# A change to a kernel

A Trainium2 kernel in Tile. Each change is traced through the code before it is run; then its result is given, and at the end why.

## The inputs

From the reference program:

~~~python
D_MODEL = 2048
BATCH = 1
SEQ = 256
DEPTH = 1
DEC_BATCH = 8
DEC_SEQ = 4
PAST_LEN = 2048
PAGE_SIZE = 128
MIX_WIDTH = D_MODEL
POOL_WIDTH = MIX_WIDTH // 4
POOL_WINDOWS = (2, 4, 8, 16)
POOL_GROUPS = len(POOL_WINDOWS)
POOL_GROUP_DIM = POOL_WIDTH // POOL_GROUPS
POOL_BUF = max(POOL_WINDOWS) - 1
SSD_WIDTH = MIX_WIDTH - POOL_WIDTH
SSD_HEAD_DIM = 64
SSD_HEADS = SSD_WIDTH // SSD_HEAD_DIM
SSD_GROUPS = 4
SSD_HPG = SSD_HEADS // SSD_GROUPS
D_STATE = 128
SSD_CONV = 4
SSD_CHUNK = 128
XBC_WIDTH = SSD_WIDTH + 2 * SSD_GROUPS * D_STATE
IN_WIDTH = POOL_WIDTH + SSD_WIDTH + XBC_WIDTH + SSD_HEADS
D_FF = 128 * ((8 * D_MODEL // 3 + 127) // 128)
FFN_CONV = 3
EPS = 1e-6
kernel_name = 'hybrid_pool_ssd_convffn_adaln_step'
~~~

## The kernel

This version passes the check below. Parts that the changes do not touch are left out, as marked.

~~~python
from collections import deque
from contextlib import ExitStack, contextmanager, nullcontext
import numpy as np
import concourse.bacc as _bacc
import concourse.bass as bass
import concourse.tile as _tile
from concourse import mybir
from concourse._compat import with_exitstack
from concourse.bass_utils import run_bass_kernel_spmd as _run
F32 = mybir.dt.float32
F32R = mybir.dt.float32r
AF = mybir.ActivationFunctionType
ALU = mybir.AluOpType
PSUM = bass.MemoryType.PSUM
P = 128
D = 2048
KT = D // P
NP = 256
NB, NL = 8, 4
NS = NB * NL
N = NP + NS
NC9 = 1 + NB
FT = 43
DFF = FT * P
NH = 24
HG = 6
G6 = HG * 64
XT = 20
PERM = [t for g in range(4) for t in (3 * g, 3 * g + 1, 3 * g + 2, 12 + g, 16 + g)]
UEARLY = [3, 2]
ULATE = [1, 0]
ZEARLY = 2
ET = XT + len(UEARLY) + 3 * ZEARLY
EPS = 1e-6
WU = (14, 2, 2, 2, 6)
RAW0, RAW1, RAW2 = 8, 8, 1
SPLIT0, SPLIT1, SPLIT2 = 1, 2, 2
YK = 2
AQ = (4, 4, 4, 4, 4, 4)
BLOCKS = [((0, 1), (0, 28)), ((1, 1), (0, 16)), ((1, 3), (16, 28)), ((2, 2), (0, 16)),
          ((4, 4), (0, 28)), ((8, 4), (0, 28)), ((12, 4), (0, 28))]
VIS = ([14], [1, 9], [2, 6, 10], [4], [3, 9, 15, 20], [3, 9, 15, 20], [])
TP = 0.4
TV, TL = 2.0, 2.8
GB = 4
AY = 2
RA1, RA2, RB1, RB2, RB3 = 0.5, 0.4, 1.0, 1.0, 1.0
TA, ADA_OUT = 4, 4
TK = 4
GA = (2, 3)
XM = (0, 2, 5, 9)
SM0 = 10
YC = [(0, 1), (1, 1)] + [(m, 2) for m in range(2, KT, 2)]
HB = [(0, 3), (3, 3), (6, 2)]
KGROUPS = [(0, 1), (1, 1), (2, 2), (4, 4), (8, 4), (12, 4)]
MIXK = list(range(4, KT)) + UEARLY + ULATE
NZ = 12
TW = (5, 3)
FK = 3
DGROUPS = [(0, 15), (15, 14), (29, 14)]
RAWC = 1024
CW = 3 + NP + NB * 7
CV = CW - 3
DTW = 32 + 24
K_ID, K_S4, K_S2, V_N1, V_BADA = 0, 128, 129, 193, 209
NE = 305
V_N2, V_NF, V_CW, V_CB, V_SN, V_PS, V_FW, V_FB, V_D, V_DTB, V_AL = 0, 16, 32, 112, 132, 144, 148, 277, 320, 332, 333
K_TRI, K_BT4, K_BO4, K_SEL, K_MLO, K_MHI, K_BM4, K_RC = 334, 590, 718, 846, 878, 879, 880, 888
NV = 952
def _xbc_chunks(bi):
    (k0, gk), (a, b) = BLOCKS[bi]
    mper = RAWC // (gk * P)
    cuts = [a, *([4, 8] if bi == 0 else []), *range(a + (12 if bi == 0 else mper), b, mper), b]
    return [(list(range(k0, k0 + gk)), list(range(m, n))) for m, n in zip(cuts, cuts[1:])]
def _need_order():
# ... lines 76 to 78 left out
    for bi, ((_, gk), (a, b)) in enumerate(BLOCKS[:-1]):
        chunks = {ms[0]: ci for ci, (_, ms) in enumerate(_xbc_chunks(bi))}
        for i, m in enumerate(range(a, b)):
# ... lines 82 to 84 left out
            if i in VIS[bi]:
                gi, q = next(visits)
                need += [(t, ("ada", gi, q + j)) for j in range(AQ[gi])]
                t += TV
    assert next(visits, None) is None
    return [key for _, key in sorted(need, key=lambda e: e[0])]
class _Stream:
    def __init__(self):
        self.items = {}
        self.size = 0
        self.order = []
    def add(self, key, cols):
        self.items[key] = (self.size, cols)
        self.order.append(key)
        self.size += P * cols
def _halves(nk):
    return [(0, 8), (8, nk - 8)]
def _stream():
    s = _Stream()
    def tile(key, nk):
        for h, (_, n) in enumerate(_halves(nk)):
            s.add(key + (h,), n * P)
    for gi, (k0, gk) in enumerate(KGROUPS):
        per = RAWC // (256 * gk)
        for q in range(KT // per):
            s.add(("ada", gi, q), RAWC)
        if gi == len(KGROUPS) - 1:
            s.add(("dt",), KT * NH)
    for bi in range(len(BLOCKS)):
        for ci, (ks, ms) in enumerate(_xbc_chunks(bi)):
            s.add(("xbc", bi, ci), len(ks) * len(ms) * P)
    for m in list(range(4 + 3 * ZEARLY, 16)) + ULATE:
        tile(("uz", m), KT)
    for part in (3, 4, 2, 5):
        for k in range(KT):
            for h in range(2):
                s.add(("adap", part, k, h), RAWC)
    for m in range(16):
        tile(("out", m), KT)
    for k in range(KT):
        s.add(("upk", k), 2 * FK * P)
    for j in range(FK, FT):
        tile(("gate", j), KT)
        tile(("val", j), KT)
    for gi, (k0, nk) in enumerate(DGROUPS):
        for m in range(16):
            tile(("down", gi, m), nk)
    return s
_STREAM = _stream()
@with_exitstack
def kernel_body(ctx: ExitStack, tc, ins, outs):
    nc = tc.nc
    S = _STREAM
    wflat = ins["wflat"]
    kp = ctx.enter_context(tc.tile_pool(name="kp", bufs=1))
    pm = ctx.enter_context(tc.tile_pool(name="pm", bufs=3, space=PSUM))
    px = ctx.enter_context(tc.tile_pool(name="px", bufs=4, space=PSUM))
    pa = ctx.enter_context(tc.tile_pool(name="pa", bufs=1, space=PSUM))
    def shift(pool, nbytes):
        pool.tile([P, nbytes // 4], F32, name="shift")
    def aux(name):
        return px.tile([P, 512], F32, tag="aux", name=name)
    ct = kp.tile([P, KT, NC9], F32, tag="asb", name="ct")
    nc.sync.dma_start(ct, ins["c"])
    early = kp.tile([P, NE], F32, name="early")
    vec = kp.tile([P, NV], F32, name="vec")
# ... lines 151 to 155 left out
    ones = kp.tile([P, P], F32, name="ones")
    nc.vector.memset(ones, 1.0)
    epst = kp.tile([P, 1], F32, name="epst")
    nc.vector.memset(epst, EPS)
    warm = kp.tile([P, 1], F32, name="warm")
    s4 = kp.tile([P, 1], F32, name="s4")
# ... lines 162 to 164 left out
    ada = kp.tile([P, 6, KT, NC9], F32, name="ada")
    amul = kp.tile([P, 2, KT, NC9], F32, name="amul")
    bada = early[:, V_BADA:V_BADA + 96].rearrange("p (a k) -> p a k", a=6)
    sc_c = kp.tile([P, KT, 32], F32, name="sc_c")
    nc.vector.memset(sc_c, 0.0)
    nc.scalar.activation(sc_c[:, :, 0:NC9], ct, AF.Silu)
    @contextmanager
    def in_order(*engines):
        traced = nc.cur_bb.bb.instructions
        n0 = len(traced)
        yield
        prev = {}
        for i in list(traced[n0:]):
            if i.engine in engines:
                if i.engine in prev:
                    tc.add_manual_dep(i, prev[i.engine].name, mybir.DependencyInfo(
                        mybir.DependencyClass.NoSync, mybir.DependencyReason.DATA), reason="in_order")
                prev[i.engine] = i
    wps = aux("warm")
    def warm_pe(n, rhs=None):
        for _ in range(n):
            nc.tensor.matmul(wps[:, :P], ones, ones if rhs is None else rhs, start=True, stop=True)
    xhi = [None]
    xlo = [None]
    def new_operand(name):
        xhi[0] = [kp.tile([P, N], F32R, tag="xhi", name=f"{name}h{k}", bufs=KT) for k in range(KT)]
        xlo[0] = [kp.tile([P, N], F32R, tag="xlo", name=f"{name}l{k}", bufs=KT) for k in range(KT)]
    def col_sums(ps, src, rhs, first, last):
        for c, a in enumerate((0, P, N - P)):
            nc.tensor.matmul(ps[:, c:c + 1], src[:, a:a + P], rhs, start=first and c == 0, stop=last,
                             skip_group_check=True)
    def rstd_of(ps, n, name, keep=True, mid=None, later=False):
        r3 = kp.tile([P, 3], F32, tag="r3", name="r3" + name)
# ... lines 198 to 201 left out
        pb = aux("pb" + name)
        for c, a in enumerate((0, P, N - P)):
            n0 = max(a, c * P)
            nc.tensor.matmul(pb[:, n0:a + P], r3[:, c:c + 1].to_broadcast([P, P]), ident[:, n0 - a:],
                             start=True, stop=True)
        if not keep:
            return pb[:, :N], None
        r = kp.tile([P, N], F32, tag="rstd", name=name)
        if later:
            return pb[:, :N], lambda: (nc.scalar.copy(r, pb[:, :N]), r)[1]
        nc.scalar.copy(r, pb[:, :N])
        return pb[:, :N], r
    wp = [None]
    def load(key):
        off, cols = S.items[key]
        t = wp[0].tile([P, RAWC], F32, tag="raw", name="raw_" + "_".join(map(str, key)))
        nc.sync.dma_start(t[:, :cols], wflat[off:off + P * cols].rearrange("(p n) -> p n", p=P))
        return t
# ... lines 220 to 222 left out
    def top_up():
        while queue and nloads[0] - min((n for n, _ in ahead.values()), default=nloads[0]) < RAW0 + RAW1:
            key = queue.popleft()
            ahead[key] = (nloads[0], load(key))
            nloads[0] += 1
    def fetch(key):
        return ahead.pop(key)[1]
    def split_steps(raw, a, n, name):
        hi = wp[0].tile([P, RAWC], F32R, tag="whi", name="whi_" + name)
        yield nc.scalar.copy(hi[:, :n], raw[:, a:a + n])
        lo = wp[0].tile([P, RAWC], F32R, tag="wlo", name="wlo_" + name)
        yield hi, lo, nc.vector.tensor_tensor(lo[:, :n], raw[:, a:a + n], hi[:, :n].bitcast(F32), ALU.subtract)
    def split(raw, a, n, name, urgent=True, pin=False):
        with tc.high_priority() if urgent else nullcontext():
            cast, (hi, lo, rest) = split_steps(raw, a, n, name)
        if pin:
            tc.keep_in_program_order(cast)
            tc.keep_in_program_order(rest)
        return hi, lo
    def mm3(ps, whi, wlo, c, bh, bl, first, last, n=P):
        w = slice(c * n, c * n + n)
        nc.tensor.matmul(ps, whi[:, w], bh, start=first, stop=False)
        nc.tensor.matmul(ps, whi[:, w], bl, start=False, stop=False)
        nc.tensor.matmul(ps, wlo[:, w], bh, start=False, stop=last)
    ready = {}
    def project_units(key, nk, opnd=None, order=None):
        name = "_".join(map(str, key))
        ps = pm.tile([P, 512], F32, tag="mm", name="mm_" + name)
        for h, (k0, n) in enumerate(_halves(nk)):
            hi, lo = ready.pop(key + (h,), None) or split(load(key + (h,)), 0, n * P, f"{name}_{h}")
            for i in range(n):
                k = k0 + i
                ko = order[k] if order else k
                bh, bl = (xhi[0][ko], xlo[0][ko]) if opnd is None else opnd(k)
                mm3(ps[:, :N], hi, lo, i, bh, bl, k == 0, k == nk - 1)
                if k % YK == YK - 1 or k == nk - 1:
                    yield ps
    def project(key, nk, opnd=None, order=None):
        for ps in project_units(key, nk, opnd, order):
            pass
        return ps
    def ada_mm(ps, raw, k, c0, nb, js):
        for j in js:
            c = c0 + (j - js[0]) * nb
            nc.tensor.matmul(ps[32 * j:32 * j + 32, :nb], sc_c[:, k, :], raw[:, c:c + nb],
                             start=(k == 0), stop=(k == KT - 1), tile_position=(0, 32 * j))
    def ada_sb(ps, nb, name, r=P):
        asb = kp.tile([P, 512], F32, tag="asb", name="asb_" + name)
        nc.scalar.copy(asb[0:r, :nb], ps[0:r, :nb])
        return asb
    def ada_tr(asb, nb, name, r=P):
        pt = aux("adat_" + name)
        for i in range(nb // P):
            nc.tensor.transpose(pt[:, i * r:(i + 1) * r], asb[0:r, i * P:(i + 1) * P], ident[0:r, 0:r])
        return pt
    def ada_scale(which, part, norm, k0, gk):
        nc.vector.scalar_tensor_tensor(
            out=amul[:, which, k0:k0 + gk, :], in0=ada[:, part, k0:k0 + gk, :], scalar=1.0,
            in1=norm[:, k0:k0 + gk].unsqueeze(2).to_broadcast([P, gk, NC9]),
            op0=ALU.add, op1=ALU.mult)
    def ada_group_units(gi):
        k0, gk = KGROUPS[gi]
        nj = min(2 * gk, 4)
        nb = 2 * gk * P // nj
        per = RAWC // (nj * nb)
        nq = KT // per
        ps = pa.tile([P, 512], F32, tag="ada", name=f"adag{gi}")
        kstep = 2 if gk == 1 else 1
        for q0 in range(0, nq, AQ[gi]):
            raws = [(q, fetch(("ada", gi, q)) if gi else load(("ada", gi, q)))
                    for q in range(q0, min(q0 + AQ[gi], nq))]
            order = [(q, raw, kk) for q, raw in (raws[::-1] if gi else raws) for kk in range(0, per, kstep)]
            for n, (q, raw, kk) in enumerate(order):
                if gi == 0 and kk == 0:
                    yield
                k = q * per + kk
                for j in range(nj if gk > 1 else 4):
                    if gk == 1:
                        ck, c = k + j // 2, kk * 256 + j * P
                    else:
                        ck, c = k, kk * nj * nb + j * nb
                    begun = gi > 0 and n + j > 0
                    with tc.high_priority() if begun else nullcontext():
                        i = nc.tensor.matmul(ps[32 * j:32 * j + 32, :nb], sc_c[:, ck, :], raw[:, c:c + nb],
                                             start=q0 + n == 0, stop=q0 + AQ[gi] >= nq and n + 1 == len(order),
                                             tile_position=(0, 32 * j))
                    if begun:
                        tc.keep_in_program_order(i)
            if gi and q0 + AQ[gi] < nq:
                yield
        r = 32 * nj
        if gk == 1:
            asb = ada_sb(ps, nb, f"g{gi}")
            if gi == 0:
                yield
            pt = aux(f"adat_g{gi}")
            nc.tensor.matmul(pt[:, :r], asb[:, :nb], early[:, K_S2:K_S2 + r], start=True, stop=True)
            if gi == 0:
                warm_pe(WU[4], asb[:, 0:P])
                yield
        else:
            pt = ada_tr(ada_sb(ps, nb, f"g{gi}", r), nb, f"g{gi}", r)
        for i in range(nb // P):
            o = ada[:, 0:2, k0:k0 + gk, :].rearrange("p a (b i) c -> p a b i c", b=nj // 2)[:, :, :, i, :]
            b = bada[:, 0:2, k0:k0 + gk].rearrange("p a (b i) -> p a b i", b=nj // 2)[:, :, :, i]
            src = pt[:, i * r:(i + 1) * r].rearrange("p (a b c) -> p a b c", a=2, b=nj // 2)[:, :, :, 0:NC9]
            nc.vector.tensor_tensor(o, src, b.unsqueeze(3).to_broadcast([P, 2, nj // 2, NC9]), ALU.add)
        ada_scale(0, 1, early[:, V_N1:V_N1 + KT], k0, gk)
    def ada_part_units(part, ay=1):
        ps = pa.tile([P, 512], F32, tag="ada", name=f"adap{part}")
        for k in range(KT):
            raws = [load(("adap", part, k, h)) for h in range(2)]
            for h in range(2):
                ada_mm(ps, raws[h], k, 0, 512, range(2 * h, 2 * h + 2))
            if k % ay == ay - 1:
                yield
        asb = ada_sb(ps, 512, f"p{part}")
        yield
        pt = ada_tr(asb, 512, f"p{part}")
        for i in range(4):
            o = ada[:, part].rearrange("p (j i) c -> p j i c", j=4)[:, :, i, :]
            b = bada[:, part].rearrange("p (j i) -> p j i", j=4)[:, :, i]
            src = pt[:, i * P:(i + 1) * P].rearrange("p (j c) -> p j c", j=4)[:, :, 0:NC9]
            nc.vector.tensor_tensor(o, src, b.unsqueeze(2).to_broadcast([P, 4, NC9]), ALU.add)
        if part == 4:
            ada_scale(1, 4, vec[:, V_N2:V_N2 + KT], 0, KT)
        yield
    def samp(ap):
        return ap.rearrange("p (b l) -> p b l", b=NB)
    def modulate(*args):
        for _ in modulate_steps(*args):
            pass
    def modulate_steps(xv, rstd, which, shp, k0, gk, name, eng=None, act=False):
        h = kp.tile([P, 4, N], F32, tag="hmod", name="h_" + name, bufs=2)
        hv = h[:, :gk, :]
        nc.vector.tensor_tensor(hv, xv,
                                rstd.unsqueeze(1).to_broadcast([P, gk, N]), ALU.mult)
        yield
        for i in range(gk):
            am, sh = amul[:, which, k0 + i, 0:1], ada[:, shp, k0 + i, 0:1]
            if act:
                nc.scalar.activation(h[:, i, 0:NP], h[:, i, 0:NP], AF.Identity, bias=sh, scale=am)
            else:
                nc.vector.tensor_scalar(h[:, i, 0:NP], h[:, i, 0:NP], am, sh, ALU.mult, ALU.add)
        hs = hv[:, :, NP:N].rearrange("p k (b l) -> p k b l", b=NB)
        sa = amul[:, which, k0:k0 + gk, 1:NC9].unsqueeze(3).to_broadcast([P, gk, NB, NL])
        sb = ada[:, shp, k0:k0 + gk, 1:NC9].unsqueeze(3).to_broadcast([P, gk, NB, NL])
        eng = eng or nc.gpsimd
        eng.tensor_tensor(hs, hs, sa, ALU.mult)
        eng.tensor_tensor(hs, hs, sb, ALU.add)
        yield
        for i in range(gk):
            nc.scalar.copy(xhi[0][k0 + i], h[:, i, :])
            nc.vector.tensor_tensor(xlo[0][k0 + i], h[:, i, :], xhi[0][k0 + i].bitcast(F32), ALU.subtract)
    class _W:
        def __init__(self):
            self.slots = {"raw": [], "whi": [], "wlo": []}
            self.i = {"raw": 0, "whi": 0, "wlo": 0}
        def add(self, pool, nraw, nsp):
            for tag, n in (("raw", nraw), ("whi", nsp), ("wlo", nsp)):
                m = len(self.slots[tag])
                if m:
                    r = self.i[tag] % m
                    self.slots[tag] = self.slots[tag][r:] + self.slots[tag][:r]
                    self.i[tag] = 0
                self.slots[tag] += [(pool, n)] * n
        def drop(self, pool):
            for tag, sl in self.slots.items():
                r = self.i[tag] % len(sl)
                self.slots[tag] = [x for x in sl[r:] + sl[:r] if x[0] is not pool]
                self.i[tag] = 0
        def tile(self, shape, dt, tag, name):
            pool, n = self.slots[tag][self.i[tag] % len(self.slots[tag])]
            self.i[tag] += 1
            return pool.tile(shape, dt, tag=tag, name=name, bufs=n)
    wp[0] = _W()
    wp[0].add(ctx.enter_context(tc.tile_pool(name="w1", bufs=1, side="right")), RAW1, SPLIT1)
    mx_ctx = ExitStack()
    mx = mx_ctx.enter_context(tc.tile_pool(name="mx", bufs=1))
    xa = []
    for q in range(4):
        t = mx.tile([P, 4, N], F32, tag="blk", name=f"xa{q}", bufs=4)
        nc.sync.dma_start(t, ins["x"][:, 4 * q:4 * q + 4, :])
        xa.append(t)
    def xav(k0, gk):
        return xa[k0 // 4][:, k0 % 4:k0 % 4 + gk, :]
    w0_ctx = ExitStack()
    w0 = w0_ctx.enter_context(tc.tile_pool(name="w0", bufs=1))
    shift(w0, 32)
    wp[0].add(w0, RAW0, SPLIT0)
    sx = [None]
    cvp = [mx.tile([P, 5, CW], F32, tag="cvp", name=f"cvp{g}", bufs=4) for g in range(4)]
    def cvs(g):
        return cvp[g][:, :, 3 + NP:].rearrange("p m (b l) -> p m b l", l=7)
    cvts = {}
    def cvt(g):
        if g not in cvts:
            cvts[g] = sx[0].tile([P, 5, NS], F32, tag="cvt", name=f"cvt{g}", bufs=2)
        return cvts[g]
    for g in range(4):
        nc.vector.memset(cvp[g][:, :, 0:3], 0.0)
    upp = mx.tile([P, 4, 15 + N], F32, name="upp")
    ups = mx.tile([P, 4, NB, 19], F32, name="ups")
    nc.vector.memset(upp[:, :, 0:15], 0.0)
    new_operand("h1")
    selr = mx.tile([P, 32], F32R, name="selr")
    csr = mx.tile([P, N], F32R, name="csr")
    def late_loads():
        nc.vector.tensor_copy(selr, seli)
        nc.vector.tensor_scalar(csr, vec[:, K_TRI:K_TRI + N], 0.0, None, ALU.mult)
    def late_states():
        nc.sync.dma_start(poolw, ins["pool_w"])
        n = XT * NB * 3
        st = sx[0].tile([P, n + 4 * NB * 15], F32, name="st")
        nc.sync.dma_start(st, ins["st"])
        stc.append(st[:, 0:n].rearrange("p (g m b l) -> p g m b l", g=4, m=5, b=NB))
        nc.gpsimd.tensor_copy(ups.rearrange("p m b l -> p (m b) l")[:, :, 0:15],
                              st[:, n:].rearrange("p (m l) -> p m l", l=15))
    stc = []
    poolw = mx.tile([P, 4, P], F32, name="poolw")
    dtr = {}
    etb = kp.tile([P, NB, NH], F32, name="etb")
    def dt_stage(ps):
        tmp = kp.tile([NH, 4, N], F32, tag="hmod", name="dttmp", bufs=2)
        e, z, w, xb = (tmp[:, i, :] for i in range(4))
        t = sx[0].tile([NH, 2, 3 * P], F32, tag="cf", name="dtt", bufs=2)
        dtx, dax = t[:, 0, :], t[:, 1, :]
        nc.gpsimd.memset(t[:, :, N:], 0.0)
        nc.scalar.copy(w[:, :N], ps[32:32 + NH, :N])
        nc.vector.scalar_tensor_tensor(out=xb[:, :N], in0=ps[0:NH, :N], scalar=vec[0:NH, V_DTB:V_DTB + 1],
                                       in1=w[:, :N], op0=ALU.add, op1=ALU.add)
# ... lines 454 to 466 left out
        an = sx[0].tile([NH, 1], F32, name="an")
        tc.keep_in_program_order(nc.scalar.activation(an, vec[0:NH, V_AL:V_AL + 1], AF.Exp))
        nc.vector.tensor_scalar(an, an, -1.0, None, ALU.mult)
        nc.vector.tensor_scalar(dax[:, :N], dtx[:, :N], an[:, 0:1], None, ALU.mult)
        pt = aux("dttr")
        for a in range(2):
            for c in range(3):
                o = (a * 3 + c) * NH
                with tc.high_priority() if o else nullcontext():
                    i = nc.tensor.transpose(pt[:, o:o + NH], t[:, a, c * P:c * P + P], ident[0:NH, 0:NH])
                if o:
                    tc.keep_in_program_order(i)
        tok = sx[0].tile([P, 11 * NH], F32, name="tok")
        nc.gpsimd.memset(tok[:, 6 * NH:], 0.0)
        nc.vector.tensor_copy(tok[:, 0:6 * NH], pt[:, 0:6 * NH])
        wide = [tok[:, (3 + c) * NH:(3 + c) * NH + P] for c in range(3)]
        tok = tok[:, 0:6 * NH].rearrange("p (a c h) -> p a c h", a=2, c=3)
# ... lines 484 to 492 left out
        csd = sx[0].tile([P, 2, 3, NH], F32, name="csd")
# ... lines 494 to 497 left out
        nc.vector.tensor_tensor(dte.rearrange("p c h -> p (c h)"), pc[:, 96:96 + 3 * NH],
                                cs.rearrange("p c h -> p (c h)"), ALU.subtract)
        nc.scalar.activation(dte, dte, AF.Exp)
        nc.vector.tensor_tensor(dte, dte, tok[:, 0], ALU.mult)
        dtr["dtde"] = dte
        ex = sx[0].tile([P, 2, NH], F32, name="ex")
# ... lines 504 to 507 left out
        dm = sx[0].tile([P, NB, NH], F32, tag="cm", name="dm")
        nc.vector.tensor_tensor(dm, da[:, 2:3, :].to_broadcast([P, NB, NH]),
                                vec[:, K_BM4:K_BM4 + NB].unsqueeze(2).to_broadcast([P, NB, NH]), ALU.mult)
        pb = aux("totb")
        nc.tensor.matmul(pb[:, 0:NB * NH], ones, dm.rearrange("p b h -> p (b h)"),
# ... lines 513 to 517 left out
        nc.tensor.matmul(pr[:, NP:N], wide[2], bt4[:, 0:32], start=True, stop=True)
        nc.scalar.copy(csr[0:NH, :], pr[0:NH, :N])
        nc.vector.tensor_tensor(csr[32:32 + NH, :], pr[0:NH, :N], csr[0:NH, :].bitcast(F32), ALU.subtract)
        dtr["csr"] = csr
    def xbc_units(bi):
        (_, gk), _ = BLOCKS[bi]
        end = bi + 1 == len(BLOCKS)
        for ci, (ks, ms) in enumerate(_xbc_chunks(bi)):
            key = ("xbc", bi, ci)
            hi, lo = ready.pop(key, None) or split(load(key) if end else fetch(key), 0, len(ms) * gk * P,
                                                   f"xbc{bi}_{ci}", bi < GB or end)
            for b, m in enumerate(ms):
                ps = aux(f"xbc{bi}_{m}") if bi < GB and m % 2 else pm.tile([P, 512], F32, tag="mm", name=f"xbc{bi}_{m}")
                for i, k in enumerate(ks):
                    mm3(ps[:, :N], hi, lo, b * gk + i, xhi[0][k], xlo[0][k], i == 0, i == gk - 1)
                if m < XT:
# ... lines 534 to 541 left out
                if bi == 0:
                    nc.vector.tensor_copy(row, ps[:, :N]) if m % 5 in (1, 3) else nc.scalar.copy(row, ps[:, :N])
                elif samples is None or not end:
                    nc.vector.tensor_tensor(row, row, ps[:, :N], ALU.add)
# ... lines 546 to 552 left out
    def drain(gen):
        for _ in gen:
            pass
    cfs = {}
    def conv_group(g):
        cf = sx[0].tile([P, 5, CW], F32, tag="cf", name=f"cf{g}", bufs=2)
# ... lines 559 to 574 left out
        ncv = sx[0].tile([P, 5, 27], F32, tag="ncv", name=f"ncv{g}")
# ... lines 576 to 583 left out
    zy = [mx.tile([P, 3, N], F32, name=f"zy{g}") for g in range(ZEARLY)] + [None] * (4 - ZEARLY)
    zdone = {(g, t) for g in range(ZEARLY) for t in range(3)}
    h0t = {}
    ssq = kp.tile([P, N], F32, tag="ssx", name="ssq")
    sbx = kp.tile([P, P + G6], F32, name="sbx")
    def load_h0(g):
        for i, (b0, nb) in enumerate(HB):
            t = mx.tile([P, 3, G6], F32, tag="blk", name=f"h0_{g}_{i}", bufs=4)
            nc.sync.dma_start(t[:, 0:nb, :], ins["h0"][b0:b0 + nb, :, g, :].rearrange("b p n -> p b n"))
            h0t[g, i] = t
    def h0b(g, b):
        return h0t[g, b // 3][:, b % 3, :]
    def bc64(ap):
        return ap.unsqueeze(2).to_broadcast([ap.shape[0], HG, 64])
    def heads(ap):
        return ap.rearrange("p (h q) -> p h q", h=HG)
    def ssd_group(g):
        cf = cfs[g]
        cff = cf.rearrange("p m n -> p (m n)")
        def toks(r, c):
            return cff[:, r * CW + c * P:r * CW + c * P + P]
        hs = slice(HG * g, HG * g + HG)
        dt = dtr["dt"]
        xdt = kp.tile([P, 3, G6], F32, tag="hmod", name=f"xdt{g}", bufs=2)
        xde = kp.tile([P, 3, G6], F32, tag="hmod", name=f"xde{g}", bufs=2)
# ... lines 609 to 615 left out
        bt = sx[0].tile([P, 3, P], F32, tag="bt", name=f"bt{g}")
        pt = aux(f"bt{g}")
# ... lines 618 to 624 left out
        cb = sx[0].tile([P, N], F32, tag="cb", name=f"cb{g}")
# ... lines 626 to 630 left out
        s1 = sx[0].tile([P, G6], F32, tag="s1", name=f"s1_{g}")
# ... lines 632 to 634 left out
        hf = sx[0].tile([P, G6], F32, tag="hf", name=f"hf{g}")
# ... lines 636 to 640 left out
        s2 = sx[0].tile([P, G6], F32, tag="s2", name=f"s2_{g}")
# ... lines 642 to 644 left out
        cm = sx[0].tile([P, NB * 36], F32, tag="cm", name=f"cm{g}")
        nc.gpsimd.memset(cm, 0.0)
        nc.gpsimd.tensor_copy(cm.rearrange("p (b k) -> p b k", k=36)[:, :, 0:NL], samp(cf[:, 4, NP:N]))
        py = aux(f"yo{g}")
# ... lines 649 to 654 left out
        yo = sx[0].tile([P, G6], F32, tag="yo", name=f"yo{g}")
# ... lines 656 to 660 left out
        def decays(t):
            e = sx[0].tile([P, 2, N], F32, tag="e", name=f"e{g}_{t}", bufs=2)
            ec = sx[0].tile([P, 2, P], F32, tag="ec", name=f"ec{g}_{t}", bufs=2)
# ... lines 664 to 675 left out
        def outputs(t, e, ec):
# ... lines 677 to 697 left out
            sq = kp.tile([P, N], F32, tag="xsq", name=f"ysq{g}_{t}", bufs=2)
# ... lines 699 to 715 left out
    def zy_of(g):
        if zy[g] is None:
            zy[g] = mx.tile([P, 3, N], F32, tag="cvp", name=f"zy{g}", bufs=4)
        return zy[g]
    pout = []
    def pool_units(g):
# ... lines 722 to 724 left out
        for st in range(g + 1):
            tp = kp.tile([P, 15 + NP], F32, tag="xsq", name=f"pp{g}_{st}", bufs=2)
            ts_ = sx[0].tile([P, NB, 19], F32, tag="pools", name=f"pq{g}_{st}", bufs=2)
# ... lines 728 to 732 left out
        if not pout:
            pout.append(mx.tile([P, 4, N], F32, tag="cvp", name="pout", bufs=4))
# ... lines 735 to 743 left out
        ps = aux(f"pool{g}")
# ... lines 745 to 747 left out
    def uz_units(m):
        for ps in project_units(("uz", m), KT, order=MIXK if m == ULATE[-1] else None):
            yield
        if m < 4:
            nc.scalar.copy(upp[:, m, 15:15 + NP], ps[:, 0:NP])
            nc.scalar.copy(ups[:, m, :, 15:19], samp(ps[:, NP:N]))
        else:
            g, t = divmod(m - 4, 3)
            nc.scalar.activation(zy_of(g)[:, t, :], ps[:, :N], AF.Silu)
            zdone.add((g, t))
    def chain(*gens):
        for gn in gens:
            yield from gn
    adas = chain(*(ada_part_units(p, AY) for p in (2, 3, 4)))
    with in_order(*(e.engine for e in (nc.tensor, nc.scalar, nc.vector))):
        nc.scalar.activation(warm, sc_c[:, 0, 0:1], AF.Sqrt, scale=0.0)
        warm_pe(WU[0])
        ssum = aux("ssum1")
        for q in range(4):
            sq = kp.tile([P, 4, N], F32, tag="hmod", name=f"sq{q}", bufs=2)
# ... lines 768 to 771 left out
            for i in range(4):
                nc.tensor.matmul(ssum[32 * i:32 * i + 32, :N], ones[:, 0:32], sq[:, i, :],
                                 start=(q == 0), stop=(q == 3), tile_position=(0, 32 * i))
            warm_pe(WU[1], sq[:, 0, 0:P])
        cond = ada_group_units(0)
        next(cond)
        nc.sync.dma_start(early, ins["early"])
        first = [load(("xbc", 0, ci)) for ci in range(2)]
        sqs = kp.tile([P, N], F32, tag="xsq", name="sqs", bufs=2)
        nc.vector.tensor_copy(sqs, ssum[:, :N])
        next(cond)
        ssum = aux("ssum1b")
        col_sums(ssum, sqs, s4, True, True)
        next(cond)
        rstd1p, rstd1 = rstd_of(ssum, D, "rstd1", mid=lambda: (next(cond), next(cond)), later=True)
        mod = modulate_steps(xav(0, KGROUPS[0][1]), rstd1p, 0, 0, 0, KGROUPS[0][1], "g0", nc.vector, True)
        next(mod)
        next(cond)
        drain(cond)
        parts = [split_steps(t, 0, len(ms) * P, f"xbc0_{i}") for i, (t, (_, ms)) in
                 enumerate(zip(first, _xbc_chunks(0)))]
        for p in parts:
            next(p)
        next(mod)
        ready["xbc", 0, 0] = next(parts[0])[:2]
        drain(mod)
        rstd1 = rstd1()
        ready["xbc", 0, 1] = next(parts[1])[:2]
        mod = modulate_steps(xav(*KGROUPS[1]), rstd1, 0, 0, *KGROUPS[1], "g1", nc.vector, True)
        next(mod)
    def next_groups():
        for gi in range(1, len(KGROUPS)):
            k0, gk = KGROUPS[gi]
            yield from ada_group_units(gi)
            drain(mod if gi == 1 else modulate_steps(xav(k0, gk), rstd1, 0, 0, k0, gk, f"g{gi}", None, True))
            yield
    nxt = next_groups()
    conv0 = conv_group(0)
    def zip2(a, b):
        a, b = iter(a), iter(b)
        live = 2
        while live:
            live = 0
            for gn in (a, b):
                try:
                    next(gn)
                    live += 1
                    yield
                except StopIteration:
                    pass
    def h0s(g):
        load_h0(g)
        yield
    def take(gn, n):
        for _ in range(n):
            next(gn)
            yield
    ssd3 = ssd_group(3)
# ... lines 830 to 833 left out
    def pull(gn, rate):
        credit[id(gn)] = credit.get(id(gn), 0.0) + rate
        while credit[id(gn)] >= 1:
            credit[id(gn)] -= 1
            next(gn, None)
    nloads[0] = len(first) + KT // 4
    for bi in range(len(BLOCKS)):
        last = bi + 1 == len(BLOCKS)
        top_up()
        if last:
            wp[0].drop(w0)
            w0_ctx.close()
            sx[0] = mx_ctx.enter_context(tc.tile_pool(name="sx", bufs=1, reuse_waits="tile"))
            raw = load(("dt",))[:, :KT * NH].rearrange("p (k h) -> p k h", h=NH)
            wdt = wp[0].tile([P, RAWC], F32R, tag="whi", name="whi_dt")
            with tc.high_priority():
                nc.gpsimd.memset(wdt.bitcast(F32), 0.0)
                both = wdt[:, :DTW * KT].rearrange("p (k c) -> p k c", c=DTW)
                nc.scalar.copy(both[:, :, 0:NH], raw)
                nc.vector.tensor_tensor(both[:, :, 32:32 + NH], raw, both[:, :, 0:NH].bitcast(F32), ALU.subtract)
            ps = pm.tile([P, 512], F32, tag="mm", name="mm_dt")
            for k in range(KT):
                w = wdt[:, DTW * k:DTW * k + P]
                nc.tensor.matmul(ps[:, :N], w, xhi[0][k], start=k == 0, stop=False)
                nc.tensor.matmul(ps[:, :N], w, xlo[0][k], start=False, stop=k == KT - 1)
            late_states()
            dt_stage(ps)
        elif bi == 4:
            nc.sync.dma_start(vec, ins["vec"])
        elif bi == 5:
            late_loads()
        for i, m in enumerate(xbc_units(bi)):
            if not last:
                top_up()
                if bi == 0 and i in (3, 7, 13):
                    ci = {3: 2, 7: 3, 13: 4}[i]
                    ready["xbc", 0, ci] = split(fetch(("xbc", 0, ci)), 0, len(_xbc_chunks(0)[ci][1]) * P,
                                                f"xbc0_{ci}", pin=True)
                if i in VIS[bi]:
                    next(nxt)
                    top_up()
            else:
# ... lines 876 to 880 left out
    for m in list(range(4 + 3 * ZEARLY, 16)) + ULATE:
        for _ in uz_units(m):
# ... lines 883 to 890 left out
        if m < 4:
            late[m] = pool_units(m)
            next(late[m])
    pull(adas, TA / AY)
    for h, (_, n) in enumerate(_halves(KT)):
        ready[("out", 0, h)] = split(load(("out", 0, h)), 0, n * P, f"out_0_{h}")
    drain(back)
    npl = kp.tile([P, 4, 135], F32, tag="hmod", name="npl", bufs=2)
# ... lines 899 to 902 left out
    def mix_pool(g):
        nc.scalar.copy(xhi[0][g], pout[0][:, g, :])
        nc.vector.tensor_tensor(xlo[0][g], pout[0][:, g, :], xhi[0][g].bitcast(F32), ALU.subtract)
    for g in range(4):
        for t in range(3):
# ... lines 908 to 910 left out
            nc.vector.scalar_tensor_tensor(out=xlo[0][k], in0=zy[g][:, t, :], scalar=gv,
                                           in1=xhi[0][k].bitcast(F32), op0=ALU.mult, op1=ALU.subtract)
    def out_units(m):
        pz = pm.tile([P, 512], F32, tag="mm", name=f"mm_out_{m}")
        pp = aux(f"mm_outp_{m}")
        for h, (k0, n) in enumerate(_halves(KT)):
            hi, lo = ready.pop(("out", m, h), None) or split(load(("out", m, h)), 0, n * P, f"out_{m}_{h}")
            for i in range(n):
                k = k0 + i
                mm3((pz if k < NZ else pp)[:, :N], hi, lo, i, xhi[0][MIXK[k]], xlo[0][MIXK[k]],
                    k in (0, NZ), k in (NZ - 1, KT - 1))
                if k % YK == YK - 1:
                    yield pz, pp
    out0 = out_units(0)
    for i in range(KT // YK):
        ps0 = next(out0)
        if i == 1:
            for gn in late.values():
# ... lines 929 to 936 left out
    ff = ctx.enter_context(tc.tile_pool(name="ff", bufs=1, reuse_waits="tile"))
    w2 = ctx.enter_context(tc.tile_pool(name="w2", bufs=1, reuse_waits="tile"))
    shift(w2, 192)
    x = ff.tile([P, KT, N], F32, name="x")
    NG = 2 + NP + NB * 6
    rt = [kp.tile([P, N], F32, tag="ssx", name="rt2")]
    def residual(ps, part, m):
        nc.vector.scalar_tensor_tensor(out=x[:, m, 0:NP], in0=ps[:, 0:NP], scalar=ada[:, part, m, 0:1],
                                       in1=x[:, m, 0:NP], op0=ALU.mult, op1=ALU.add)
        t = kp.tile([P, NB, NL], F32, tag="rsd", name=f"rs{part}_{m}", bufs=2)
        nc.vector.tensor_tensor(t, samp(ps[:, NP:N]),
                                ada[:, part, m, 1:NC9].unsqueeze(2).to_broadcast([P, NB, NL]), ALU.mult)
        xs = samp(x[:, m, NP:N])
        (nc.vector if m == KT - 1 else nc.gpsimd).tensor_tensor(xs, xs, t, ALU.add)
    def out_norm(pz, m):
        t = ff.tile([P, NG], F32, tag="gc", name=f"oz{m}", bufs=2)[:, :N]
        nc.vector.tensor_tensor(t, pz[:, :N], rstdy, ALU.mult)
        residual(t, 2, m)
    def squares(m, name):
        sq = kp.tile([P, N], F32, tag="xsq", name=f"sq{name}_{m}", bufs=2)
        for c in [slice(0, NP), slice(NP, N)] if m == KT - 1 else [slice(0, N)]:
            nc.scalar.activation(sq[:, c], x[:, m, c], AF.Square)
        if m == 0:
            nc.gpsimd.tensor_copy(rt[0], sq)
        elif m < KT - 1:
            nc.gpsimd.tensor_tensor(rt[0], rt[0], sq, ALU.add)
        else:
            sq_last[0] = sq
        if m == KT - 3:
            nc.scalar.activation(warm, sq[:, 0:1], AF.Sqrt)
    sq_last = [None]
    def final_sum(name, rname, keep=True):
        ps = fsum.pop()
        col_sums(ps, sq_last[0], ones[:, 0:1], False, True)
        return rstd_of(ps, D, rname, keep)
    fsum = []
    def all_but_last(name):
        ps = aux(name)
        fsum.append(ps)
        col_sums(ps, rt[0], ones[:, 0:1], True, False)
    for m in range(16):
        if m in XM:
            sl = slice(4 * XM.index(m), 4 * XM.index(m) + 4)
            nc.sync.dma_start(x[:, sl, :], ins["x"][:, sl, :])
        if m == 5:
            wp[0].add(w2, RAW2, SPLIT2)
        if m == 0:
            out_norm(ps0[0], m)
        else:
            for i, (pz, pp) in enumerate(out_units(m)):
                if m == KT - 1 and i == 5:
                    all_but_last("ssum2")
                if i == NZ // YK - 1:
                    out_norm(pz, m)
        residual(ps0[1] if m == 0 else pp, 2, m)
        squares(m, "a")
        pull(adas, (1 + (m >= 14 - ADA_OUT)) / AY)
        if m == 13:
            drain(adas)
    adag2 = ada_part_units(5)
    for k in range(2):
        ready[("upk", k)] = split(load(("upk", k)), 0, 2 * FK * P, f"upk{k}")
    for _ in range(GA[0]):
        next(adag2)
    rstd2p, rstd2 = final_sum("ssum2", "rstd2")
    for _ in range(GA[1]):
        next(adag2)
    new_operand("h2")
    up0 = [(pm.tile([P, 512], F32, tag="mm", name=f"mm_up{i}") if i < 3 else aux(f"mm_up{i}"))
           for i in range(2 * FK)]
    for k0, n in [(0, 1), (1, 1)] + [(k, 2) for k in range(2, KT, 2)]:
        modulate(x[:, k0:k0 + n, :], rstd2 if k0 > 1 else rstd2p, 1, 3, k0, n, f"n{k0}")
        for k in range(k0, k0 + n):
            hi, lo = ready.pop(("upk", k), None) or split(load(("upk", k)), 0, 2 * FK * P, f"upk{k}")
            for i in range(2 * FK):
                mm3(up0[i][:, :N], hi, lo, i, xhi[0][k], xlo[0][k], k == 0, k == KT - 1)
    stf = ff.tile([P, FT, NB, 2], F32, name="stf")
    nc.gpsimd.dma_start(stf, ins["st_ffn"])
    nff = ff.tile([P, FT, 18], F32, name="nff")
    acts = {}
    def up_pair(j):
        pg = up0[2 * j] if j < FK else project(("gate", j), KT)
        gb = ff.tile([P, NG], F32, tag="gb", name=f"gb{j}", bufs=2)
        gs = gb[:, 2 + NP:].rearrange("p (b l) -> p b l", b=NB)
        nc.gpsimd.memset(gb[:, 0:2], 0.0)
        nc.gpsimd.tensor_copy(gs[:, :, 0:2], stf[:, j])
        nc.scalar.copy(gb[:, 2:2 + NP], pg[:, 0:NP])
        nc.scalar.copy(gs[:, :, 2:6], samp(pg[:, NP:N]))
        nc.gpsimd.tensor_copy(nff[:, j, 0:2], gb[:, NP:NP + 2])
        nc.gpsimd.tensor_copy(nff[:, j, 2:18].rearrange("p (b l) -> p b l", b=NB), gs[:, :, 4:6])
        fw = V_FW + 3 * j
        gc = ff.tile([P, NG], F32, tag="gc", name=f"gc{j}", bufs=2)
        nv = NG - 2
        nc.vector.tensor_scalar(gc[:, :nv], gb[:, 0:nv], vec[:, fw:fw + 1], vec[:, V_FB + j:V_FB + j + 1],
                                ALU.mult, ALU.add)
        for i in (1, 2):
            nc.vector.scalar_tensor_tensor(out=gc[:, :nv], in0=gb[:, i:i + nv], scalar=vec[:, fw + i:fw + i + 1],
                                           in1=gc[:, :nv], op0=ALU.mult, op1=ALU.add)
        nc.scalar.activation(gc[:, :nv], gc[:, :nv], AF.Silu)
        pv = up0[2 * j + 1] if j < FK else project(("val", j), KT)
        act = ff.tile([P, N], F32, tag="act", name=f"act{j}", bufs=2)
        nc.vector.tensor_tensor(act[:, 0:NP], gc[:, 0:NP], pv[:, 0:NP], ALU.mult)
        gcs = gc[:, 2 + NP:].rearrange("p (b l) -> p b l", b=NB)[:, :, 0:NL]
        nc.vector.tensor_tensor(samp(act[:, NP:N]), gcs, samp(pv[:, NP:N]), ALU.mult)
        ah = ff.tile([P, N], F32R, tag="ah", name=f"ah{j}", bufs=17)
        al = ff.tile([P, N], F32R, tag="al", name=f"al{j}", bufs=17)
        nc.scalar.copy(ah, act)
        nc.vector.tensor_tensor(al, act, ah.bitcast(F32), ALU.subtract)
        acts[j] = (ah, al)
    def state_units():
        def load_states(g, b):
            t = kp.tile([P, 2, G6], F32, tag="hmod", name=f"hst{g}_{b}", bufs=2)
            nc.sync.dma_start(t, ins["h0"][b:b + 2, :, g, :].rearrange("b p n -> p b n"))
            return t
        for g in range(4):
            sq = kp.tile([P, P + G6], F32, tag="hmod", name=f"sq{g}", bufs=2)
# ... lines 1053 to 1055 left out
            sp = kp.tile([P, P + G6], F32R, tag="hmod", name=f"sp{g}", bufs=2)
            nc.scalar.copy(sp, sq)
            bq = kp.tile([P, P], F32, tag="ssx", name=f"bq{g}")
            nc.vector.scalar_tensor_tensor(out=bq, in0=sp[:, 0:P].bitcast(F32), scalar=vec[:, K_MLO:K_MLO + 1],
                                           in1=sq[:, 0:P], op0=ALU.mult, op1=ALU.add)
            xm = kp.tile([P, G6], F32R, tag="asb", name=f"xm{g}")
            nc.vector.scalar_tensor_tensor(out=xm, in0=sp[:, P:].bitcast(F32), scalar=vec[:, K_MHI:K_MHI + 1],
                                           in1=sq[:, P:], op0=ALU.mult, op1=ALU.add)
            for b in range(0, NB, 2):
                hv = load_states(g, b)
                bm = kp.tile([P, 2, P], F32R, tag="xsq", name=f"bm{g}_{b}", bufs=2)
                nc.vector.tensor_tensor(bm, bq.unsqueeze(1).to_broadcast([P, 2, P]),
                                        vec[:, K_BM4 + b:K_BM4 + b + 2].unsqueeze(2).to_broadcast([P, 2, P]),
                                        ALU.mult)
                yield
                for i in range(2):
                    hh = hv[:, i, :].rearrange("p (h q) -> p h q", h=HG)
                    nc.gpsimd.tensor_tensor(hh, hh, bc64(etb[:, b + i, HG * g:HG * g + HG]), ALU.mult)
                    ph = aux(f"hs{g}_{b + i}")
                    nc.tensor.matmul(ph[:, :G6], bm[:, i, :], xm, start=True, stop=True)
                    nc.vector.tensor_tensor(hv[:, i, :], hv[:, i, :], ph[:, :G6], ALU.add)
                nc.gpsimd.dma_start(outs["o_ssms"][b:b + 2, :, g, :].rearrange("b p n -> p b n"), hv)
                yield
    states = state_units()
    xf = [None]
    def down(gi):
        k0, nk = DGROUPS[gi]
        last = gi == len(DGROUPS) - 1
        for m in range(16):
            for i, ps in enumerate(project_units(("down", gi, m), nk, lambda k: acts[k0 + k])):
                if last and m == KT - 1 and i == 5:
                    all_but_last("ssumf")
            residual(ps, 5, m)
            if last:
                squares(m, "f")
                nc.scalar.activation(xf[0][m], x[:, m, :], AF.Identity, scale=vec[:, V_NF + m:V_NF + m + 1])
    for gi, (k0, nk) in enumerate(DGROUPS):
        for j in range(k0, k0 + nk):
            up_pair(j)
            if gi == 0 and j >= 3:
                next(adag2, None)
                next(adag2, None)
            if j >= SM0:
                next(states, None)
            if gi and j == k0:
                drain(adag2)
                down(gi - 1)
    drain(states)
    nc.gpsimd.dma_start(outs["o_ffn"], nff)
    rt[0] = kp.tile([P, N], F32, tag="ssx", name="rtf")
    xf[0] = [kp.tile([P, N], F32, tag="xhi", name=f"xf{m}", bufs=KT) for m in range(KT)]
    down(len(DGROUPS) - 1)
    tl = pm.tile([P, 512], F32, tag="mm", name="tail")
    def tail_pe(n):
        for _ in range(n):
            nc.tensor.matmul(tl[:, :P], ones, ones, start=True, stop=True)
    tail_pe(TW[0])
    sqw = sq_last[0]
    psf = fsum.pop()
    col_sums(psf, sqw, ones[:, 0:1], False, True)
    tail_pe(TW[1])
    rstdf, _ = rstd_of(psf, D, "rstdf", False)
    for i, (m0, n) in enumerate(YC):
        sl = slice(m0, m0 + n)
        for m in range(m0, m0 + n):
            nc.vector.tensor_tensor(x[:, m, :], xf[0][m], rstdf, ALU.mult)
        (nc.sync if i % 2 == 0 else nc.scalar).dma_start(outs["o_y"][:, sl, :], x[:, sl, :])
def _ftile(a):
    t = a.shape[0] // P
    return np.ascontiguousarray(np.moveaxis(a.reshape((t, P) + a.shape[1:]), 0, 1))
def _layout(inp):
# ... lines 1127 to 1132 left out
    def put(o, a, to=vec):
        a = _ftile(a)
        a = a.reshape(P, -1)
        to[:, o:o + a.shape[1]] = a
# ... lines 1137 to 1149 left out
    k[:, K_TRI:K_TRI + 2 * P] = np.tile(i[:, None] <= i[None, :], (1, 2))
    l32, m32 = np.arange(32)[:, None], np.arange(32)[None, :]
    same = l32 // NL == m32 // NL
    k[:32, K_BT4:K_BT4 + P] = np.tile(same & (l32 <= m32), (1, 4))
    k[:32, K_BO4:K_BO4 + P] = np.tile(same, (1, 4))
    k[:, K_SEL:K_SEL + 32] = np.tile(np.eye(32), (4, 1))
# ... lines 1156 to 1161 left out
    early[:, K_S2:K_S2 + 64] = np.tile(np.eye(64), (2, 1))
# ... lines 1163 to 1170 left out
    def tiles(mat):
        return mat.reshape(mat.shape[0] // P, P, mat.shape[1] // P, P)
# ... lines 1173 to 1180 left out
    for key in _STREAM.order:
        o, cols = _STREAM.items[key]
        kind = key[0]
        if kind == "ada":
            k0, gk = KGROUPS[key[1]]
            per = RAWC // (256 * gk)
            s = wa[key[2] * per:(key[2] + 1) * per, :, 0:2, k0:k0 + gk]
            s = s.transpose(1, 0, 2, 3, 4)
# ... lines 1189 to 1202 left out
            mat, m0 = full[kind]
            a, n = _halves(KT)[key[-1]]
            if key[:2] == ("uz", ULATE[-1]):
                mat = mat[MIXK]
            s = mat[a:a + n, :, m0 + key[1]].transpose(1, 0, 2)
        w[o:o + P * cols] = s.reshape(-1)
    r["wflat"] = w
    return r
_OUTS = {
    "o_y": (P, KT, N),
    "o_conv": (P, XT, 27),
    "o_ffn": (P, FT, 18),
    "o_pool": (P, 4, 135),
    "o_ssmp": (4, P, G6),
    "o_ssms": (NB, P, 4, G6),
}
def _feat(a):
    a = np.moveaxis(a, 0, 1)
    return a.reshape((a.shape[0] * P,) + a.shape[2:])
def kernel(**inputs):
    ins = _layout(inputs)
    nc = _bacc.Bacc("TRN2", target_bir_lowering=False, num_devices=1, dynamic_dma_scratch_size=8192)
    i = {n: nc.dram_tensor(n, a.shape, F32, kind="ExternalInput").ap() for n, a in ins.items()}
    o = {n: nc.dram_tensor(n, s, F32, kind="ExternalOutput").ap() for n, s in _OUTS.items()}
    with _tile.TileContext(nc) as tc:
        kernel_body(tc, i, o)
    r = _run(nc, [ins], core_ids=[0]).results[0]
    y = _feat(r["o_y"]).T
    inv = np.empty(XT, np.int64)
    inv[PERM] = np.arange(XT)
    cv = _feat(r["o_conv"][:, inv])
    ff, pl = _feat(r["o_ffn"]), _feat(r["o_pool"])
    ssp = r["o_ssmp"].reshape(4, P, HG, 64).transpose(0, 2, 3, 1).reshape(1, 1, NH, 64, P)
    sss = r["o_ssms"].reshape(NB, P, 4, HG, 64).transpose(0, 2, 3, 4, 1).reshape(1, NB, NH, 64, P)
    def prm(a, n):
        return np.ascontiguousarray(a[:, 0:n].T)[None, None]
    def smp(a, n):
        return np.ascontiguousarray(a[:, n:].reshape(-1, NB, n).transpose(1, 2, 0))[None]
    return (np.ascontiguousarray(y[0:NP])[None],
            np.ascontiguousarray(y[NP:]).reshape(NB, NL, D),
            prm(pl, 15), prm(cv, 3), np.ascontiguousarray(ssp), prm(ff, 2),
            smp(pl, 15), smp(cv, 3), np.ascontiguousarray(sss), smp(ff, 2))
~~~

## The check

Each version is built for the chip and then run in the instruction-level simulator with its race detector on. The run must end, and the outputs must be finite and agree with the reference within bounds. A version can fail by a data race, a semaphore race, a deadlock, NaN or inf, wrong values, a read of memory that it has not written, or a refusal by the build. The simulator fills memory that was never written with NaN and refuses most reads of bytes that still belong to an earlier tile. Tile gives a tile its slot at its first write; tiles of one tag take their slots in the order in which the code first writes them, while other ready work may be reordered; a deadlock over slots is found when the kernel is built. The race detector takes semaphore waits and drains, with what follows from them, as order. Queue order serves between TensorE's matmuls and transposes, except in the row-tile case below; on another engine it does not order a compute instruction's write after an earlier compute instruction's read, whatever the distance. It also counts as data races, when nothing orders them, two engines on one PSUM bank and 32-partition quadrant, reads included; two matmuls from different row tiles of one tiling mode into one bank and quadrant; and two Pool instructions in which different Q7 cores both read or both write the same 16 partitions, the cores being counted from each operand's start partition. A wait on an engine's compute instruction covers its earlier compute instructions. Most reads of SBUF or PSUM bytes last written under another tensor's name are refused, padding included.

## Change 1, to the kernel above

~~~diff
--- before.py
+++ after.py
@@ -328,10 +328,34 @@
             src = pt[:, i * r:(i + 1) * r].rearrange("p (a b c) -> p a b c", a=2, b=nj // 2)[:, :, :, 0:NC9]
             nc.vector.tensor_tensor(o, src, b.unsqueeze(3).to_broadcast([P, 2, nj // 2, NC9]), ALU.add)
         ada_scale(0, 1, early[:, V_N1:V_N1 + KT], k0, gk)
-    def ada_part_units(part, ay=1):
+    def two_pass_operand(pool):
+        r = pool.tile([P, KT, 32], F32R, name="sc_r")
+        nc.gpsimd.memset(r.bitcast(F32), 0.0)
+        nc.scalar.copy(r[:, :, 0:NC9], sc_c[:, :, 0:NC9])
+        nc.vector.tensor_tensor(r[:, :, NC9:2 * NC9], sc_c[:, :, 0:NC9], r[:, :, 0:NC9].bitcast(F32), ALU.subtract)
+        return r
+    def ada_two_pass(ps, raws, part, k):
+        parts = [split(raw, 0, RAWC, f"ada{part}_{k}_{h}") for h, raw in enumerate(raws)]
+        n = 0
+        for which in range(2):
+            for h in range(2):
+                for j in (2 * h, 2 * h + 1):
+                    with tc.high_priority() if n else nullcontext():
+                        i = nc.tensor.matmul(ps[32 * j:32 * j + 32, :], sc_r[0][:, k, :],
+                                             parts[h][which][:, 512 * (j % 2):512 * (j % 2) + 512],
+                                             start=False, stop=which == 1 and k == KT - 1, tile_position=(0, 32 * j))
+                    if n:
+                        tc.keep_in_program_order(i)
+                    n += 1
+    sc_r = [None]
+    def ada_part_units(part, ay=1, two=KT):
         ps = pa.tile([P, 512], F32, tag="ada", name=f"adap{part}")
         for k in range(KT):
             raws = [load(("adap", part, k, h)) for h in range(2)]
+            if k >= two:
+                ada_two_pass(ps, raws, part, k)
+                yield
+                continue
             for h in range(2):
                 ada_mm(ps, raws[h], k, 0, 512, range(2 * h, 2 * h + 2))
             if k % ay == ay - 1:
@@ -339,6 +363,14 @@
         asb = ada_sb(ps, 512, f"p{part}")
         yield
         pt = ada_tr(asb, 512, f"p{part}")
+        if two < KT:
+            o = ada[:, part].rearrange("p (j i) c -> p i j c", j=4)
+            b = bada[:, part].rearrange("p (j i) -> p i j", j=4).unsqueeze(3).to_broadcast([P, 4, 4, NC9])
+            src = pt.rearrange("p (i j c) -> p i j c", i=4, j=4)
+            for c in range(2):
+                nc.vector.tensor_tensor(o, src[:, :, :, c * NC9:c * NC9 + NC9], o if c else b, ALU.add)
+            yield
+            return
         for i in range(4):
             o = ada[:, part].rearrange("p (j i) c -> p j i c", j=4)[:, :, i, :]
             b = bada[:, part].rearrange("p (j i) -> p j i", j=4)[:, :, i]
@@ -993,11 +1025,14 @@
         pull(adas, (1 + (m >= 14 - ADA_OUT)) / AY)
         if m == 13:
             drain(adas)
-    adag2 = ada_part_units(5)
+    w3 = ctx.enter_context(tc.tile_pool(name="w3", bufs=1, reuse_waits="tile"))
+    sc_r[0] = two_pass_operand(w3)
+    adag2 = ada_part_units(5, two=sum(GA))
     for k in range(2):
         ready[("upk", k)] = split(load(("upk", k)), 0, 2 * FK * P, f"upk{k}")
     for _ in range(GA[0]):
         next(adag2)
+    wp[0].add(w3, 0, 1)
     rstd2p, rstd2 = final_sum("ssum2", "rstd2")
     for _ in range(GA[1]):
         next(adag2)
@@ -1093,7 +1128,6 @@
         for j in range(k0, k0 + nk):
             up_pair(j)
             if gi == 0 and j >= 3:
-                next(adag2, None)
                 next(adag2, None)
             if j >= SM0:
                 next(states, None)
~~~

### Trace

1. The hunks, in order.
- Hunk 1 adds `two_pass_operand` (tile `sc_r`, [128, 16, 32], F32R), `ada_two_pass` (tags `whi` and `wlo`, PSUM tile `ps` of tag `ada`), and the parameter `two`.
- Hunk 2 adds a final sum for `two < KT` that reads `pt` and `bada` and writes `ada[:, part]`.
- Hunk 3 opens pool `w3`, builds `sc_r`, calls part 5 with `two=sum(GA)` = 5, and adds one `whi` and one `wlo` slot from `w3`.
- Hunk 4 removes one `next(adag2, None)` per `up_pair`.

2. Who writes `sc_r`? The gpsimd memset covers all 32 columns through `r.bitcast(F32)`. The passing code already does this for `wdt`. The scalar copy writes columns 0:9 (hi), and the vector subtract writes columns 9:18 (lo). Columns 18:32 stay zero. `sc_c` was written at the start and lives in `kp`. All bytes are written under the name `sc_r` before the first matmul reads them, and all three operands are in SBUF, which gpsimd may touch.

3. The schedule of `adag2` with `ay=1`. Trips k=0,1 come from `GA[0]` and k=2,3,4 from `GA[1]`, all through `ada_mm` in fp32. Trips k=5..15 use `ada_two_pass`, one yield each. In group 0, j runs 3..14, which gives 12 calls: k=5 at j=3, k=10 at j=8, k=15 at j=13, and `ada_sb` with its yield at j=14. At gi=1, j=15, `drain(adag2)` traces the transposes and the sums before `down(0)`, whose `residual(ps, 5, m)` reads `ada[:, 5]`. The writer therefore precedes the reader.

4. Accumulation. At k=0 each j issues `start=True` on its own quadrant `32 * j`. The Trainium skill, "PSUM — Partial Sum Buffer", states that the written-bits are cleared per bank and written quadrant, so the four groups are independent. All later matmuls have `start=False` and add. Rows 32j+0..8 collect the fp32 sums for k<5 plus hi·whi and hi·wlo. Rows 32j+9..17 receive zeros for k<5, because `sc_c` columns 9:32 were memset to zero, and then lo·whi and lo·wlo. Chunk j maps to `raws[j // 2]`, columns `512 * (j % 2)`, matching `c = c0 + (j - js[0]) * nb` in `ada_mm`. `stop` is set on the four matmuls with `which == 1` at k=15, one per quadrant.

5. The final sum. `ada_tr` with r=128 places transpose i at `pt[:, 128 i : 128 i + 128]`, with column 32j+c. The view `p (i j c)` with i=4, j=4 gives c=32. Pass c=0 writes hi rows plus bias, and pass c=1 adds columns 9:18 onto `o`. `o` and `b` are both reordered to `p i j`, with feature tile k = 4j+i, as in the old loop. Each instruction has one PSUM input and three free dimensions. The early `return` skips the old loop, which the new sum replaces, and `ada_scale`, which belongs to part 4. The arithmetic holds.

6. Slots. `wp[0].add(w3, 0, 1)` appends `[(pool, 0)] * 0`, which is nothing, to `raw`, and one slot each to `whi` and `wlo`. The ring then holds 2 (w1) + 2 (w2) + 1 (w3) = 5 slots per tag. At the add, `upk0` and `upk1` occupy two of them. `add` rotates the list so the next slot comes first, so the per-pool order is kept. `ada_two_pass` takes two `whi` and two `wlo` slots, and its eight matmuls consume them at once. Every earlier tile's readers are traced before the new writer, so no cycle appears. The `ada` bank is held until j=14, and no later tile uses that tag.

7. `asb` tag. `asb_p5` is written at j=14. `states` starts at j=10 and advances once per j. Group 0 has 8 yields, at j=10..17, and `xm0` has tag `asb` with one buffer in `kp`. `xm0` is written at j=10 and read by the `ph` matmuls at j=11, 13, 15 and 17. Before the change, two calls per j put `ada_sb` at call 12 (j=8) and the transposes at call 13 (j=9), ahead of `xm0`. Now `asb_p5` is traced at j=14 and needs the single slot, which `xm0` holds until its last reader at j=17.

8. Is that a cycle? `asb_p5` waits on the state matmuls for b=4 and b=6. The transposes, the sums and the `residual` calls of `down(0)` wait on `asb_p5`. The state steps need these tiles:
- `hmod`, `xsq`: their previous holders are state tiles, since in `down` `squares` runs only in the last group.
- `aux` (4 slots), first written in code order.

The `aux` order around this point is hs0_2, hs0_3 (j=13), hs0_4, hs0_5 (j=15, traced before the drain because `next(states)` precedes it), then `adat_p5` (j=15), then hs0_6 and hs0_7 (j=17).

9. Check of the yields. j=10 runs the setup, b=0 load and first yield. j=11 runs the b=0 matmuls. j=12 and 13 handle b=2, j=14 and 15 handle b=4, and j=16 and 17 handle b=6. Lines 1053 to 1055 are left out; the printed loop alone gives these eight yields, and one extra yield there would move the first write and the reads of `xm0` one call later. The matmul into `ph` = hs0_6 reads `xm` and is traced after `adat_p5`.

10. The chain. Tiles of one tag are first written in code order, so hs0_6's first write follows the first write of `adat_p5`. That write is the transpose reading `asb_p5`. `asb_p5`'s first write needs the slot of `xm0`. `xm0` is released only after the matmuls into hs0_6 and hs0_7. The cycle is complete.

11. A second chain closes independently. `down(0)` m=0..2 fill the three `mm` slots, and their release needs `residual`, and so `ada[:, 5]`. The state matmuls need no `mm` slot, so this chain only stalls behind step 10 and is not a cycle of its own; the opening sentence of this step is withdrawn.

12. Legality of the new matmuls. The stationary operand is F32R with 32 columns at `tile_position=(0, 32 * j)`. The printed F32R matmuls elsewhere all use 128 columns, and `wdt` is read through windows of 128 columns. The PSUM page of the Trainium skill notes that float32r matmuls force col_grp=0xf, which sits badly with a column tile at 32, 64 or 96. It does not state a refusal, so this stays a possibility. It would surface while tracing, before scheduling.

13. Space. `w3` adds 2 KiB for `sc_r` plus 2 × 4 KiB. Tiles from omitted lines prevent a full total, so this is left open.

14. Weighing. The slot cycle of steps 7 to 10 follows from printed lines and the stated ordering rule, on every schedule, and would be found at build. A refusal of the column-tiled F32R matmul, or a lack of space, is possible and would come earlier, but neither is shown. The forecast is a deadlock over the `asb` and `aux` slots, with a build refusal as the next most likely outcome.

Verdict before the run: it deadlocks (chance of passing: 7 in 100).

### Result

The version deadlocked.

~~~text
DeadlockException: Deadlock detected!
Tile asb_p5_8574 (needed by I-8575, InstTensorCopy from kernel.py::271) is waiting for a slot of tag 'asb' of pool 'kp' (bufs=1); all of that tag's slots are held by xm0_8092.
Tile sq1_10315 (needed by I-10316, InstDMACopy from kernel.py::1089) is waiting for a slot of tag 'hmod' of pool 'kp' (bufs=2); all of that tag's slots are held by hst0_4_8726, hst0_6_10020.
Tile gb18_10085 (needed by I-10086, InstMemset from kernel.py::1056) is waiting for a slot of tag 'gb' of pool 'ff' (bufs=2); all of that tag's slots are held by gb16_9790, gb17_9940.
Tile raw_down_0_11_1_9450 (needed by I-9451, InstDMACopy from kernel.py::218) is waiting for a slot of tag 'raw' of pool 'w2' (bufs=1); all of that tag's slots are held by raw_down_0_7_0_9172.
Tile whi_down_0_5_1_9080 (needed by I-9081, InstTensorCopy from kernel.py::232) is waiting for a slot of tag 'whi' of pool 'w3' (bufs=1); all of that tag's slots are held by whi_down_0_3_0_8926.
Tile whi_down_0_6_0_9112 (needed by I-9113, InstTensorCopy from kernel.py::232) is waiting for a slot of tag 'whi' of pool 'w1' (bufs=2); all of that tag's slots are held by whi_down_0_3_1_8956, whi_down_0_4_0_8988.
Tile mm_down_0_3_8923 (needed by I-8930, InstMatmult from kernel.py::244) is waiting for a slot of tag 'mm' of pool 'pm' (bufs=3); all of that tag's slots are held by mm_down_0_0_8737, mm_down_0_1_8799, mm_down_0_2_8861.
Tile whi_down_0_7_0_9174 (needed by I-9175, InstTensorCopy from kernel.py::232) is waiting for a slot of tag 'whi' of pool 'w2' (bufs=2); all of that tag's slots are held by whi_down_0_4_1_9018, whi_down_0_5_0_9050.
Tile raw_down_0_10_0_9358 (needed by I-9359, InstDMACopy from kernel.py::218) is waiting for a slot of tag 'raw' of pool 'w1' (bufs=8); all of that tag's slots are held by raw_down_0_5_1_9078, raw_down_0_6_0_9110, raw_down_0_6_1_9140, raw_down_0_7_1_9202, raw_down_0_8_0_9234, raw_down_0_8_1_9264, raw_down_0_9_0_9296, raw_down_0_9_1_9326.
[cut]
~~~

## Trying a fix

Steps 7 to 10 found this. `asb_p5_8574` is traced at j=14 and waits for `xm0_8092`, the one `asb` slot. Group 0's last matmuls, at j=17, still need `xm0` and follow `adat_p5` in `aux`. The states must start after the drain at j=15.

~~~diff
--- before.py
+++ after.py
@@ -50,5 +50,5 @@
 GA = (2, 3)
 XM = (0, 2, 5, 9)
-SM0 = 10
+SM0 = 16
 YC = [(0, 1), (1, 1)] + [(m, 2) for m in range(2, KT, 2)]
 HB = [(0, 3), (3, 3), (6, 2)]
~~~

`asb_p5` and `adat_p5` are now traced by j=15, and `xm0` first at j=16, so neither waits on a state step. The 27 calls at j=16..42 leave five of the 32 yields to `drain(states)`, still before `rtf` takes `ssx` and before `squares` takes `xsq`. No space is added. What remains is a fault of the F32R column tiles or of `w3` that shows only in simulation; the chance of that is moderate. Chance of passing: 81 in 100.

The patched version was refused by the build.

~~~text
DOES NOT COMPILE: (Matmult: I-6788)Source Kernel "kernel:"File "kernel.py",line 344 [INTERNAL_ERROR] [NCC_IXCG864] ISA check failed
 6# 0x000055985F3D359B in bin/walrus_driver
[cut]
~~~

### A second try, on top of the first

The deadlock is gone, so its cause held, and a fault that it hid now shows: the build refuses `Matmult: I-6788` at line 344 with `NCC_IXCG864`, an ISA check. Line 344 is the matmul that change 1 adds in `ada_two_pass`; the trace is cut and names no field. The instruction takes a 32-column F32R operand at `tile_position=(0, 32 * j)`. Step 12 named the likely reason: F32R forces the whole column group. `mm3` and `wdt` give F32R matmuls 128 columns and no tile position. One repair takes 128 columns that still put chunk j in rows 32j to 32j+17: a window of 128 columns, starting at 96 - 32j, over 18 operand columns at 96 with zeros on both sides. The matmuls then share all rows, so `stop` belongs on the eighth alone. Padding all of `sc_r` would take more space; two buffers of 256 columns take its 2 KiB.

~~~diff
--- before.py
+++ after.py
@@ -330,10 +330,12 @@
         ada_scale(0, 1, early[:, V_N1:V_N1 + KT], k0, gk)
     def two_pass_operand(pool):
-        r = pool.tile([P, KT, 32], F32R, name="sc_r")
+        r = pool.tile([P, 2, 256], F32R, name="sc_r")
         nc.gpsimd.memset(r.bitcast(F32), 0.0)
-        nc.scalar.copy(r[:, :, 0:NC9], sc_c[:, :, 0:NC9])
-        nc.vector.tensor_tensor(r[:, :, NC9:2 * NC9], sc_c[:, :, 0:NC9], r[:, :, 0:NC9].bitcast(F32), ALU.subtract)
         return r
     def ada_two_pass(ps, raws, part, k):
+        r = sc_r[0][:, k % 2, :]
+        nc.scalar.copy(r[:, 96:96 + NC9], sc_c[:, k, 0:NC9])
+        nc.vector.tensor_tensor(r[:, 96 + NC9:96 + 2 * NC9], sc_c[:, k, 0:NC9],
+                                r[:, 96:96 + NC9].bitcast(F32), ALU.subtract)
         parts = [split(raw, 0, RAWC, f"ada{part}_{k}_{h}") for h, raw in enumerate(raws)]
         n = 0
@@ -342,7 +344,7 @@
                 for j in (2 * h, 2 * h + 1):
                     with tc.high_priority() if n else nullcontext():
-                        i = nc.tensor.matmul(ps[32 * j:32 * j + 32, :], sc_r[0][:, k, :],
+                        i = nc.tensor.matmul(ps, r[:, 96 - 32 * j:96 - 32 * j + P],
                                              parts[h][which][:, 512 * (j % 2):512 * (j % 2) + 512],
-                                             start=False, stop=which == 1 and k == KT - 1, tile_position=(0, 32 * j))
+                                             start=False, stop=n == 7 and k == KT - 1)
                     if n:
                         tc.keep_in_program_order(i)
~~~

The new matmuls take the printed F32R form: 128 columns and no column tile. Windows start at 96, 64, 32 and 0 and end by column 224; foreign rows gain zero. The fp32 matmuls of k=0 have set the bits in all four quadrants. `w3` keeps its size, and each trip rewrites only 18 columns, ordered after the matmuls of two trips before. The main risk is a group check that rejects a wide matmul continuing four column-tiled groups. Chance of passing: 77 in 100.

The patched version passed the check.

The run bears out both repairs in the simulator's check; the patched version was not run on a chip. It cures the fault but gives up the states' start at `SM0 = 10` and the one-off operand. "must start after the drain" is too strong: with `SM0 = 15`, `xm0` would still follow `asb_p5`. "at j=17" and "first at j=16" are likely one early, and "leave five" too few: the counts skip left-out lines. Which part the ISA check refused was not isolated.

## Why change 1 failed

The rule that decides the first fault comes from the description of the check: tiles of one tag are first written in code order, so a matmul that releases a slot can stand, through another tag, behind the reader of the tile that waits for it.

The second fault rests on a rule of the instruction. The Trainium skill, "PSUM — Partial Sum Buffer", states that float32r matmuls force the column-group field to cover the whole array. This likely conflicts with a column tile of 32 columns. The patched matmuls are 128 columns wide without a column tile, and the build accepts them. The zeros in the window keep chunk j's products in its own quadrant and add zero to the other three.

On a chip. The build stops while the instructions are being ordered, so no program exists and nothing reaches a chip.

The trace in hindsight. Steps 7 and 10 decided it: `asb_p5` at j=14 against the slot of `xm0`.

Step 11's "A second chain closes independently" was false and was withdrawn in place. The trips of `states` in steps 7 to 9 are likely one too early: `hst0_4_8726` stands just before `mm_down_0_0_8737` (j=15), so b=4 was loaded at j=15, and the left-out lines of `state_units` likely hold one more yield. Then `xm0` is written at j=11 and read until j=18. Step 8's `aux` order is then false too, since hs0_4 and hs0_5 also follow `adat_p5`. The cycle of step 10 stands.

Step 12's doubt was justified, but "It would surface while tracing, before scheduling" was false, as was the "earlier" of step 14: the refusal of the F32R matmul came only once the deadlock was gone. Step 13's space sufficed in the patched version, whose `w3` has the same total.

To carry over. When a change alters how often an interleaved generator is advanced, recount the trip at which each of its tiles is first written. For a tag whose slots are all taken, check that the last reader of the holder whose slot the newcomer needs is not ordered, through another tag's write order, behind the newcomer's readers. When a change also gives a matmul a new dtype, check its column tile against the printed matmuls of that dtype: a deadlock found first can hide the refusal.
